# Two-layer transformer with mixed attention, memory cross-attention and gated FFN

A Trainium2 kernel in Tile, and a series of changes to it. Each change is traced through the code, then its result is given.

The kernel runs two layers on 256 rows of width 2048 as one unrolled program: `run` builds a list of weight groups, and `drive` issues their matmuls while queued generators for norms, attention heads and transposes are stepped between them. Weight blocks are loaded into `raw` tiles and split into high and low fp32r parts; each group's product is formed in PSUM and handed to its `done` callback. Most activations live in tiles of the tag `slot`, TensorE transposes go through `tp` banks, scores through `att` banks, and norm statistics into `const` tiles tagged by their name. The `const` pool is made, in lines left out, with `bufs=1`, which is one slot for each tag. The generators fix only the order in which instructions are written. The framework derives the semaphores from each tile's accesses and frees a tile's slot after its last accessor.

## The inputs

The reference program's inputs, by name, type and shape:

~~~text
x: float32 [1, 256, 2048]
mem: float32 [1, 256, 2048]
positions: int32 [1, 256]
g_mix: float32 [2, 2048]
w_in: float32 [2, 2048, 4804]
b_f: float32 [2, 4]
g_cq: float32 [2, 384]
g_ckv: float32 [2, 256]
w_uq: float32 [2, 384, 768]
w_ukv: float32 [2, 256, 1024]
sgu_ln_g: float32 [2, 512]
sgu_ln_b: float32 [2, 512]
w_s: float32 [2, 4, 128, 128]
b_s: float32 [2, 4, 128]
lam_q1: float32 [2, 64]
lam_k1: float32 [2, 64]
lam_q2: float32 [2, 64]
lam_k2: float32 [2, 64]
g_diff: float32 [2, 128]
w_o: float32 [2, 2048, 2048]
g_mem: float32 [2048]
g_cross: float32 [2, 2048]
w_cq: float32 [2, 2048, 512]
w_ck: float32 [2, 2048, 512]
w_cv: float32 [2, 2048, 512]
w_co: float32 [2, 512, 2048]
g_ffn: float32 [2, 2048]
w_gate: float32 [2, 2048, 5632]
w_up: float32 [2, 2048, 5632]
w_down: float32 [2, 5632, 2048]
g_final: float32 [2048]
~~~

## The kernel

This version passes the check below. Parts that the changes do not touch are left out, as marked.

~~~python
import math
from collections import deque
from contextlib import ExitStack
import numpy as np
import concourse.bass as bass
import concourse.tile as tile
from concourse import mybir
from concourse.masks import make_identity
F32 = mybir.dt.float32
F32R = mybir.dt.float32r
I32 = mybir.dt.int32
AF = mybir.ActivationFunctionType
ALU = mybir.AluOpType
AX = mybir.AxisListType
PSUM = bass.MemoryType.PSUM
P = 128
T = 2
S = T * P
D = 2048
L = 2
EPS = 1e-6
NC = 4
NEG = -3.0e38
FFN = 5632
NCH = FFN // 512
COLS = dict(
# ... lines 27 to 29 left out
SLOTS = 21
AHEAD = 3
LEAD = 8
O_ORDER = [4, 5, 6, 7, 12, 13, 14, 15, 0, 1, 2, 3, 8, 9, 10, 11]
RAWS = 4
POOLED = ("wco", "wo", "cq", "fk", "fv")
PI_LO = float(np.nextafter(np.float32(np.pi), np.float32(0)))
MAGIC = 1.5 * 2.0 ** 23
def _two_pi_parts():
    def cut(v, bits):
        m, e = math.frexp(v)
        return math.ldexp(math.floor(m * 2 ** bits), e - bits)
    c1 = cut(2 * math.pi, 12)
    c2 = cut(2 * math.pi - c1, 12)
    c3 = float(np.float32(2 * math.pi - c1 - c2))
    return c1, c2, c3
def _freqs():
    f = [500000.0 ** (-i / r) for r in (64, 16) for i in range(0, r, 2)]
    return np.broadcast_to(np.array(f, np.float64).astype(np.float32), (P, 40)).copy()
class Task:
    def __init__(self, gen, deps=()):
        self.gen, self.done, self.deps = gen, False, deps
    def step(self):
        if not self.done:
            try:
                next(self.gen)
            except StopIteration:
                self.done = True
    def drain(self):
        for t in self.deps:
            t.drain()
        while not self.done:
            self.step()
class Until:
    def __init__(self, task, cond):
        self.task, self.cond = task, cond
    def drain(self):
        while not self.cond():
            self.task.step()
class Split:
    def __init__(self, n):
        self.parts, self.tasks, self.lazy = [None] * n, [[] for _ in range(n)], None
        self.late = None
    def prepare(self, k):
        if self.lazy is not None:
            self.lazy[k].drain()
    def need(self, k):
        for t in self.tasks[k // 4]:
            t.drain()
        if self.late is not None and k >= 2:
            self.late.drain()
    def hi(self, k):
        return self.parts[k // 4][0][:, k % 4, :]
    def lo(self, k):
        return self.parts[k // 4][1][:, k % 4, :]
class Group:
    def __init__(self, name, blocks, ncols, xs, turned, done, ks=None, last=False, begin=None, hold=0):
        self.name, self.blocks, self.ncols, self.xs, self.turned, self.done = name, blocks, ncols, xs, turned, done
        self.ks = list(range(sum(k for _, k in blocks))) if ks is None else ks
        self.last, self.begin, self.hold = last, begin, hold
        self.ps = None
class Unit:
    def __init__(self, group, block, k0, n, i):
        self.group, self.block, self.k0, self.n, self.i = group, block, k0, n, i
class Block:
    def __init__(self, src, cols):
        self.src, self.cols, self.raw = src, cols, None
class Kernel:
    def __init__(self, ctx, tc, a, out):
        self.tc, self.nc, self.a, self.out = tc, tc.nc, a, out
        pool = lambda n, b, **k: ctx.enter_context(tc.tile_pool(name=n, bufs=b, **k))
# ... lines 101 to 111 left out
    def slot(self, name, dtype=F32, shape=(P, 4, 256)):
        return self.slots.tile(list(shape), dtype, tag="slot", name=name)
    def split_tile(self, name):
        return (self.slot(name + "_hi", F32R), self.slot(name + "_lo", F32R))
    def bank(self, name):
        return self.psa.tile([P, 512], F32, tag="att", name=name)
    def tbank(self, name):
        return self.pst.tile([P, 512], F32, tag="tp", name=name)
    def sm(self, name, n, bufs=None):
        return self.small.tile([P, n], F32, tag=f"sm_{name}", name=name, bufs=bufs)
    def soon(self, gen, deps=()):
        t = Task(gen, deps)
        self.urgent.append(t)
        return t
    def later(self, gen):
        def f():
            yield
            yield from gen
        t = Task(f())
        self.background.append(t)
        return t
    @staticmethod
    def wait(*tasks):
        while not all(t.done for t in tasks):
            yield
    def step(self):
        for t in list(self.urgent):
            t.step()
        self.urgent = [t for t in self.urgent if not t.done]
        for t in list(self.background)[:2]:
            t.step()
        self.background = deque(t for t in self.background if not t.done)
    def high(self, src, hi, scale=None):
        if scale is None:
            self.nc.scalar.copy(hi, src)
        else:
            self.nc.scalar.activation(hi, src, AF.Identity, bias=0.0, scale=scale)
    def low(self, src, hi, lo, scale=None, eng=None):
        if scale is None:
            (eng or self.nc.vector).tensor_tensor(out=lo, in0=src, in1=hi.bitcast(F32), op=ALU.subtract)
        else:
            self.nc.vector.scalar_tensor_tensor(out=lo, in0=src, scalar=scale, in1=hi.bitcast(F32), op0=ALU.mult, op1=ALU.subtract)
    def split(self, src, hi, lo, scale=None, eng=None):
        self.high(src, hi, scale)
        self.low(src, hi, lo, scale, eng)
    def split_turned(self, tv, part, j0, gains):
        n = tv.shape[1]
        for i in range(n):
            self.high(tv[:, i, :], part[0][:, j0 + i, :], gains[:, i : i + 1])
        for i in range(n):
            self.low(tv[:, i, :], part[0][:, j0 + i, :], part[1][:, j0 + i, :], gains[:, i : i + 1])
# ... lines 163 to 199 left out
    def convert(self, u):
        nc, b, nw = self.nc, u.block, u.n * u.group.ncols
        at = self.blocks_.index(b)
        while self.fetched < min(len(self.blocks_), at + RAWS):
            f = self.blocks_[self.fetched]
            f.raw = self.raw.tile([P, 2048], F32, tag="raw", name="raw")
# ... lines 206 to 214 left out
        u.hi = self.whl.tile([P, 1024], F32R, tag="whi", name="whi")
        u.lo = self.whl.tile([P, 1024], F32R, tag="wlo", name="wlo")
        self.split(b.raw[:, u.k0 * u.group.ncols : u.k0 * u.group.ncols + nw], u.hi[:, :nw], u.lo[:, :nw], eng=nc.gpsimd if u.group.name in POOLED and u.i % 4 == 0 else None)
    def operands(self, u):
        g = u.group
        if g.ps is None:
            if g.last:
                g.ps = [self.bank(g.name) for _ in range(T)]
            else:
                w = self.psw.tile([P, 2, 512], F32, tag="w", name=g.name)
# ... lines 225 to 248 left out
    def blocks(self, name, l, g=None, kper=4):
        ap = self.a[name][l] if g is None else self.a[name][l, g]
        return [(ap[b], kper) for b in range(ap.shape[0])]
    def power(self, dst, src, n):
        self.nc.gpsimd.tensor_tensor(out=dst, in0=src, in1=self.mhalf[:, :n], op=ALU.pow)
    def rms(self, sumsq, n, width, name):
        v = self.sm(name + "v", n)
        self.nc.vector.tensor_scalar(v[:], sumsq, 1.0 / width, EPS, ALU.mult, ALU.add)
        r = self.sm(name, n)
        self.power(r[:], v[:], n)
        return r
    def square_sum(self, src, acc):
        junk = self.work.tile([P, 512], F32, tag="junk", name="junk", bufs=1)
        self.nc.scalar.activation(junk[:, : src.shape[-1]], src, AF.Square, accum_out=acc)
    def new_norm(self, name):
        stats = self.const.tile([P, T * NC], F32, name=name + "st")
        return Split(NC), stats[:].rearrange("p (t c) -> p t c", t=T)
    def norm_chunk(self, st, c, g, name, early):
# ... lines 267 to 276 left out
        for b in range(2):
            tv = raw[:, 2 * b : 2 * b + 2, :] if early else self.turn(xc, 2 * b, 2, "xT")
            self.split_turned(tv, part, 2 * b, self.gains[:, g, 4 * c + 2 * b : 4 * c + 2 * b + 2])
            yield
    def finish_norm(self, stats, name, res):
        ss = self.sm(name + "ss", T)
        self.nc.vector.tensor_reduce(ss[:], stats[:], AX.X, ALU.add)
        res.append(self.rms(ss[:], T, D, name))
        yield
    def spread(self, r, name, rb):
        nc = self.nc
        dg = self.work.tile([P, S], F32, tag="diag", name="diag", bufs=1)
        for t in range(T):
            nc.vector.tensor_scalar(dg[:, t * P : (t + 1) * P], self.ident[:], r[:, t : t + 1], None, ALU.mult)
        yield
        ps = self.bank(name + "ps")
        nc.tensor.matmul(ps[:, :S], self.ones[:], dg[:], start=True, stop=True)
        nc.scalar.copy(rb[:], ps[:, :S])
    @staticmethod
    def twice(ap):
        return ap.unsqueeze(1).to_broadcast([P, 2, S])
    def out_turned(self, ps, dst, rb=None, scale=None):
        nc = self.nc
        for b in range((dst.shape[1] + 1) // 2):
# ... lines 301 to 304 left out
            if rb is None:
                nc.scalar.mul(o, i, 1.0 if scale is None else scale)
            elif scale is None:
                nc.vector.tensor_tensor(out=o, in0=i, in1=self.twice(rb[:]), op=ALU.mult)
            else:
                nc.vector.scalar_tensor_tensor(out=o, in0=i, scalar=scale, in1=self.twice(rb[:]), op0=ALU.mult, op1=ALU.mult)
    def times(self, r, scale):
        if scale is None:
            return r
        rs = self.sm("rs", T)
        self.nc.vector.tensor_scalar(rs[:], r[:], scale, None, ALU.mult)
        return rs
    def out_natural(self, ps, lo, n, dst, r=None):
        nc = self.nc
        for t in range(T):
            o, i = dst[:, t, :], ps[t][:, lo : lo + n]
            if r is None:
                nc.scalar.copy(o, i)
            else:
                nc.scalar.mul(o, i, r[:, t : t + 1])
    def turn(self, nat, j0, n, name):
        tp = self.tbank(name)
        for j in range(n):
            for t in range(T):
                self.nc.tensor.transpose(tp[:, j * S + t * P : j * S + (t + 1) * P], nat[:, t, (j0 + j) * P : (j0 + j + 1) * P], self.ident[:])
        return tp[:].rearrange("p (j s) -> p j s", j=2)[:, :n, :]
    def turn_blocks(self, nat, dst, n=4):
        src = nat.rearrange("p t (c b i) -> p t c b i", c=4, b=4)
        for i in range(16):
            a, b = i % 4, i // 4
            o = dst[32 * b : 32 * b + 32].rearrange("p c (t a j) -> p t c a j", t=T, a=4)
            self.nc.vector.transpose(o[:, :, :, a, :], src[32 * a : 32 * a + 32, :, :, b, :])
            if i % n == n - 1:
                yield
    def scores(self, pairs, name="s"):
        ps = self.bank(name)
        first = True
        for q, off, nk in ((1, 0, S), (0, S, P)):
            for n, (x, y) in enumerate(pairs):
                if x.dtype == F32R:
                    nk = S
                self.nc.tensor.matmul(ps[:, off : off + nk], x[:, q * P : (q + 1) * P], y[:, :nk], start=first, stop=(q == 0 and n == len(pairs) - 1))
                first = False
        return ps
    def soft(self, ps, name):
        nc = self.nc
        p = self.work.tile([P, 512], F32, tag="p", name=name + "p", bufs=6)
        nm = self.sm("nm", 2, bufs=4)
        sums = self.sm("sums", 2, bufs=4)
        for i, (off, nk, mask) in enumerate(((0, S, self.mask[:, :]), (S, P, self.mask[:, P:]))):
            nc.vector.tensor_tensor_reduce(
                out=p[:, off : off + nk], in0=ps[:, off : off + nk], in1=mask, scale=-1.0, scalar=3.0e38,
                op0=ALU.add, op1=ALU.min, accum_out=nm[:, i : i + 1],
            )
            nc.scalar.activation(
                p[:, off : off + nk], p[:, off : off + nk], AF.Exp, bias=nm[:, i : i + 1], scale=-1.0, accum_out=sums[:, i : i + 1],
            )
        return p, sums
    def inverse(self, sums):
        inv = self.sm("inv", 2, bufs=4)
        self.nc.vector.reciprocal(inv[:], sums[:])
        return inv
    def normalise(self, p, inv):
        for i, (off, nk) in enumerate(((0, S), (S, P))):
            self.nc.vector.tensor_scalar(p[:, off : off + nk], p[:, off : off + nk], inv[:, i : i + 1], None, ALU.mult)
    def turn_p(self, p, name):
        nc = self.nc
        ps = self.tbank(name)
        nc.tensor.transpose(ps[:, 0:P], p[:, S : S + P], self.ident[:])
        nc.tensor.transpose(ps[:, P : 2 * P], p[:, 0:P], self.ident[:])
        nc.tensor.transpose(ps[:, 2 * P : 3 * P], p[:, P : 2 * P], self.ident[:])
        pt = self.work.tile([P, 384], F32, tag="pt", name=name + "t", bufs=3)
        nc.scalar.copy(pt[:], ps[:, :384])
        return pt
    def attend(self, h, pairs, v, y, name):
        nc = self.nc
        p, sums = self.soft(self.scores(pairs, name + "s"), name)
        yield
        self.normalise(p, self.inverse(sums))
        yield
        yield
        pt = self.turn_p(p, name + "pt")
        yield
        yield
        o = self.bank(name + "o")
        nc.tensor.matmul(o[:, 0:S], v[:, 0, h * P : (h + 1) * P], pt[:, 0:S], start=True, stop=False)
        nc.tensor.matmul(o[:, P:S], v[:, 1, h * P : (h + 1) * P], pt[:, S : S + P], start=False, stop=True)
        self.split(o[:, :S], y[0][:, h, :], y[1][:, h, :])
    def attend_diff(self, h, l, dq, dk, dv, on, ss):
        nc = self.nc
        maps = [self.bank("d%ds" % (i + 1)) for i in range(2)]
        for q, off, nk in ((1, 0, S), (0, S, P)):
            for i, ps in enumerate(maps):
                r = slice(64 * i, 64 * i + 64)
                nc.tensor.matmul(ps[:, off : off + nk], dq[r, h, q * P : (q + 1) * P], dk[r, h, :nk], start=(q == 1), stop=(q == 0))
        (p1, s1), (p2, s2) = [self.soft(ps, "d%d" % (i + 1)) for i, ps in enumerate(maps)]
        yield
        yield
        self.normalise(p1, self.inverse(s1))
        c2 = self.sm("c2", 2)
        nc.vector.tensor_scalar(c2[:], self.inverse(s2)[:], self.neglam[:, l : l + 1], None, ALU.mult)
        for i, (off, nk) in enumerate(((0, S), (S, P))):
            nc.vector.scalar_tensor_tensor(out=p1[:, off : off + nk], in0=p2[:, off : off + nk], scalar=c2[:, i : i + 1], in1=p1[:, off : off + nk], op0=ALU.mult, op1=ALU.add)
        yield
        yield
        yield
        pt = self.turn_p(p1, "dpt")
        yield
        yield
        o = self.bank("do")
        hs = slice(h * P, (h + 1) * P)
        nc.tensor.matmul(o[:, 0:P], pt[:, 0:P], dv[:, 0, hs], start=True, stop=False)
        nc.tensor.matmul(o[:, P:S], pt[:, P:S], dv[:, 0, hs], start=False, stop=False)
        nc.tensor.matmul(o[:, P:S], pt[:, S : S + P], dv[:, 1, hs], start=False, stop=True)
        nc.vector.tensor_copy(on[:, :, hs], o[:, :S].rearrange("p (t d) -> p t d", t=T))
        yield
        for t in range(T):
            self.square_sum(on[:, t, hs], ss[:, 4 * t + h : 4 * t + h + 1])
    def finish_diff(self, l, heads, on, ss, y):
        nc = self.nc
        for t in heads:
            t.drain()
        lam_init = 0.8 - 0.6 * math.exp(-0.3 * l)
        rd = self.rms(ss[:], 8, P, "drms")
        nc.gpsimd.tensor_scalar(rd[:], rd[:], 1.0 - lam_init, None, ALU.mult)
        for t in range(T):
            ov = on[:, t, :].rearrange("p (h d) -> p h d", h=4)
            nc.gpsimd.tensor_tensor(out=ov, in0=ov, in1=rd[:, 4 * t : 4 * t + 4].unsqueeze(2).to_broadcast([P, 4, P]), op=ALU.mult)
        yield
        yield
        raw = self.slot("ydT")
        yield from self.turn_blocks(on[:], raw)
        for b in range(2):
            self.split(raw[:, 2 * b : 2 * b + 2, :], y[0][:, 2 * b : 2 * b + 2, :], y[1][:, 2 * b : 2 * b + 2, :], self.gsm[:, l, 5:6])
            yield
    def rope(self, x, heads, width, half, cos, sin):
        eng = self.nc.gpsimd
        xv = x.rearrange("p t (h w) -> p t h w", h=heads)
        tmp = self.slot("rope", shape=(P, 4, T, heads, half))
        x1, x2 = xv[:, :, :, 0:half], xv[:, :, :, half : 2 * half]
        c = cos.unsqueeze(2).to_broadcast([P, T, heads, half])
        s = sin.unsqueeze(2).to_broadcast([P, T, heads, half])
        m = [tmp[:, i] for i in range(4)]
        eng.tensor_tensor(out=m[0], in0=x1, in1=c, op=ALU.mult)
        eng.tensor_tensor(out=m[1], in0=x2, in1=s, op=ALU.mult)
        eng.tensor_tensor(out=m[2], in0=x1, in1=s, op=ALU.mult)
        eng.tensor_tensor(out=m[3], in0=x2, in1=c, op=ALU.mult)
        eng.tensor_tensor(out=x1, in0=m[0], in1=m[1], op=ALU.subtract)
        eng.tensor_tensor(out=x2, in0=m[2], in1=m[3], op=ALU.add)
    def constants(self):
        nc, a, c = self.nc, self.a, self.const
        self.gains = c.tile([P, 7, 16], F32, name="gains")
        nc.scalar.dma_start(self.gains[:], a["gains"])
        self.warm = c.tile([P, 1], F32, name="warm")
        self.ones = c.tile([P, P], F32, name="ones")
        nc.vector.memset(self.ones[:], 1.0)
        self.ident = c.tile([P, P], F32, name="ident")
        make_identity(nc, self.ident[:])
        self.mhalf = c.tile([P, 8], F32, name="mhalf")
        nc.vector.memset(self.mhalf[:], -0.5)
        nc.scalar.copy(self.warm[:], self.ones[:, 0:1])
    def constants_mix(self):
        nc, a, c = self.nc, self.a, self.const
        self.gsm = c.tile([P, L, 6], F32, name="gsm")
        nc.gpsimd.dma_start(self.gsm[:], a["gsm"])
        self.bf = c.tile([P, L * 4], F32, name="bf")
        nc.gpsimd.dma_start(self.bf[:], a["bf"].partition_broadcast(P))
        posi = c.tile([P, T], I32, name="posi")
        nc.gpsimd.dma_start(posi[:], a["pos"])
        fr = c.tile([P, 40], F32, name="fr")
        nc.gpsimd.dma_start(fr[:], a["freqs"])
        lq = self.work.tile([1, L, 4, 64], F32, tag="lq", name="lq", bufs=1)
        nc.gpsimd.dma_start(lq[:].rearrange("p l i d -> p (l i d)"), a["lam"])
        self.mask = c.tile([P, S], F32, name="mask")
        nc.gpsimd.memset(self.mask[:], 0.0)
        nc.gpsimd.affine_select(out=self.mask[:, P:], in_=self.mask[:, P:], compare_op=ALU.is_ge, fill=NEG, base=0, pattern=[[-1, P]], channel_multiplier=1)
        self.upper = c.tile([P, 3 * P], F32, name="upper")
        nc.gpsimd.memset(self.upper[:, 0:P], 0.0)
        nc.gpsimd.memset(self.upper[:, P:], 1.0)
        nc.gpsimd.affine_select(out=self.upper[:, P : 2 * P], in_=self.upper[:, P : 2 * P], compare_op=ALU.is_ge, fill=0.0, base=0, pattern=[[1, P]], channel_multiplier=-1)
        for _ in range(8):
            yield
        self.pick = c.tile([P, 6], F32, name="pick")
# ... lines 488 to 491 left out
        dots = c.tile([1, L, 2], F32, name="dots")
        lj = c.tile([1, 64], F32, name="lj")
# ... lines 494 to 496 left out
        ex = c.tile([1, L, 2], F32, name="ex")
        nc.scalar.activation(ex[:], dots[:], AF.Exp)
        yield
        nl = c.tile([1, L], F32, name="nl")
# ... lines 501 to 504 left out
        yield
        ps = self.bank("lam")
        nc.tensor.matmul(ps[:, :L], self.ones[0:1, :], nl[:], start=True, stop=True)
        self.neglam = c.tile([P, L], F32, name="neglam")
        nc.scalar.copy(self.neglam[:], ps[:, :L])
        pos = c.tile([P, T], F32, name="pos")
        nc.vector.tensor_copy(pos[:], posi[:])
        ang = c.tile([P, T, 40], F32, name="ang")
        for t in range(T):
            nc.vector.tensor_scalar(ang[:, t, :], fr[:], pos[:, t : t + 1], None, ALU.mult)
        kk = c.tile([P, T, 40], F32, name="kk")
        c1, c2, c3 = _two_pi_parts()
        for f in (2.0 ** 20, 2.0 ** 10, 1.0):
            nc.vector.tensor_scalar(kk[:], ang[:], 1.0 / (2 * math.pi * f), MAGIC, ALU.mult, ALU.add)
            nc.vector.tensor_scalar(kk[:], kk[:], MAGIC, None, ALU.subtract)
            for cc in (c1, c2, c3):
                nc.vector.scalar_tensor_tensor(out=ang[:], in0=kk[:], scalar=-cc * f, in1=ang[:], op0=ALU.mult, op1=ALU.add)
            yield
        nc.vector.tensor_scalar(ang[:], ang[:], PI_LO, -PI_LO, ALU.min, ALU.max)
        self.sin = c.tile([P, T, 40], F32, name="sin")
        self.cos = c.tile([P, T, 40], F32, name="cos")
# ... lines 526 to 530 left out
        nc.scalar.activation(self.cos[:], kk[:], AF.Sin)
    def latent(self, nat, w, nk, off, l, name, xs):
        nc = self.nc
        ss = self.sm(name + "ss", T)
        for t in range(T):
            self.square_sum(nat[:, t, :], ss[:, t : t + 1])
        rc = self.rms(ss[:], T, w, name + "r")
        for _ in range(3):
# ... lines 539 to 543 left out
        part = xs.parts[0]
        for b in range((nk + 1) // 2):
            n = min(2, nk - 2 * b)
            tv = self.turn(nat, 2 * b, n, name + "tp")
            self.split_turned(tv, part, 2 * b, self.gsm[:, l, off + 2 * b : off + 2 * b + n])
            yield
    def gates(self, z, rows):
# ... lines 551 to 559 left out
        lf2 = self.work.tile([P, T, 4, 32], F32, tag="lf2", name="lf2", bufs=1)
# ... lines 561 to 584 left out
    def diff_operand(self, nat, dst, n):
        self.rope(nat, 8, 64, 8, self.cos[:, :, 32:40], self.sin[:, :, 32:40])
        yield
        yield
        yield from self.turn_blocks(nat, dst, n)
# ... lines 590 to 603 left out
    def gate_weights(self, l, wsT, bs, lnw):
        nc, a = self.nc, self.a
        nc.gpsimd.dma_start(wsT[:], a["w_sT"][l])
        nc.gpsimd.dma_start(bs[:], a["b_s"][l])
        nc.gpsimd.dma_start(lnw[:].rearrange("p i d -> p (i d)"), a["ln"][l].partition_broadcast(P))
        yield
        yield
        nc.gpsimd.affine_select(out=wsT[:], in_=wsT[:], compare_op=ALU.is_ge, fill=0.0, base=0, pattern=[[0, 4], [1, P]], channel_multiplier=-1)
    def gate_norm(self, v, lnw):
        nc = self.nc
        for t in range(T):
# ... lines 615 to 619 left out
            nc.vector.tensor_scalar(ve[:], mv[:, 1:2], EPS, None, ALU.add)
            rs = self.sm("lnr", 1)
            self.power(rs[:], ve[:], 1)
            yield
            nc.vector.tensor_scalar(v[:, t, :], v[:, t, :], mv[:, 0:1], rs[:], ALU.subtract, ALU.mult)
            nc.gpsimd.tensor_tensor(out=v[:, t, :], in0=v[:, t, :], in1=lnw[:, 0, :], op=ALU.mult)
            nc.gpsimd.tensor_tensor(out=v[:, t, :], in0=v[:, t, :], in1=lnw[:, 1, :], op=ALU.add)
            yield
    def gate_mix(self, u, v, wsT, bs, y):
        nc = self.nc
        for t in range(T):
            mx = self.bank("mx")
            for g in range(4):
                hs = slice(g * P, (g + 1) * P)
                nc.tensor.matmul(mx[:, hs], wsT[:, g, :], v[:, t, hs], start=(g == 0), stop=(g == 3))
            for g in range(4):
                hs = slice(g * P, (g + 1) * P)
                nc.vector.scalar_tensor_tensor(out=u[:, t, hs], in0=mx[:, hs], scalar=bs[:, g : g + 1], in1=u[:, t, hs], op0=ALU.add, op1=ALU.mult)
        yield
        raw = self.slot("ysT")
        yield from self.turn_blocks(u[:], raw)
        for b in range(2):
            self.split(raw[:, 2 * b : 2 * b + 2, :], y[0][:, 2 * b : 2 * b + 2, :], y[1][:, 2 * b : 2 * b + 2, :])
            yield
    def mixers(self, l, norm, st, mem):
        y = Split(4)
        s = {}
        hT, rr = norm[0], norm[2]
        cqT, ckvT = Split(1), Split(1)
        def out_dq(ps):
            yield from self.wait(norm[3], self.ready)
            done_turned("dq", 64.0 ** -0.5, self.diff_operand)(ps)
        def done_dq(ps):
            s["dq0"] = self.soon(out_dq(ps), [norm[3], self.ready])
        def done_m1(ps):
            s["dq0"].drain()
# ... lines 656 to 674 left out
        def done_turned(name, scale, turn):
            def f(ps):
                nat = self.slot(name, shape=(P, T, 512))
                self.out_natural(ps, 0, 512, nat, self.times(rr[0], scale))
                s[name] = self.slot(name + "T")
                s["t" + name] = self.soon(turn(nat[:], s[name], 2))
            return f
        def done_latent(name, scale=None):
            def f(ps):
                s[name] = self.slot(name)
                t = s["t" + name] = self.soon(self.out_turned(ps, s[name], None, scale))
                t.drain()
            return f
        def done_uqr(ps):
            s["qr"] = self.slot("qr", shape=(P, T, 256))
            for t in range(T):
                self.nc.scalar.mul(s["qr"][:, t, :], ps[t][:, :256], 192.0 ** -0.5)
            s["qrT"] = self.slot("qrT", shape=(P, 2, S))
            s["rot"] = self.soon(self.mla_rotary(s["qr"], s["qrT"], s["kr"], s["krT"]))
        def done_uv(ps):
            s["lv"] = self.slot("lv", shape=(P, T, 512))
            self.out_natural(ps, 0, 512, s["lv"])
            y.parts[1] = self.split_tile("ym")
            def head(h):
                yield from self.wait(s["rot"], s["tuqn"], s["tukn"])
                yield
                b = (h % 2) * 64
                pairs = [(s["uqn"][:, h, :], s["ukn"][:, h, :]), (s["qrT"][b : b + 64, h // 2, :], s["krT"][b : b + 64, :])]
                yield from self.attend(h, pairs, s["lv"], y.parts[1], "m")
            y.tasks[1] = [self.later(head(h)) for h in range(4)]
        def done_dv(ps):
            dv = self.slot("dv", shape=(P, T, 512))
            self.out_natural(ps, 0, 512, dv, rr[0])
            def all_heads():
                on = self.slot("on", shape=(P, T, 512))
                ss = self.sm("dss", 8, bufs=1)
                yield from self.wait(s["tdq"], s["tdk"])
                heads = [Task(self.attend_diff(h, l, s["dq"], s["dk"], dv, on, ss)) for h in range(4)]
                i = 0
                while not heads[-1].done:
                    for t in heads[: i // 3 + 1]:
                        t.step()
                    i += 1
                    yield
                y.parts[3] = self.split_tile("yd")
                yield from self.finish_diff(l, heads, on, ss, y.parts[3])
            y.tasks[3] = [self.later(all_heads())]
        def done_fv(ps):
# ... lines 723 to 725 left out
            def head(h):
                yield from self.wait(s["gates"], s["tfq"], s["tfk"])
                yield
                rows = s["rows"][32 * h : 32 * h + 4]
                yield from self.attend(h, [(rows[:, 1, :], rows[:, 0, :]), (s["fq"][:, h, :], s["fk"][:, h, :])], fv, y.parts[0], "f")
            y.tasks[0] = [self.later(head(h)) for h in range(4)]
        def done_v(ps):
# ... lines 733 to 740 left out
        def done_u(ps):
# ... lines 742 to 745 left out
            def mix():
                s["gw"].drain()
                s["gn"].drain()
                yield from self.gate_mix(u, s["v"], s["ws"], s["bs"], y.parts[2])
            y.tasks[2] = [self.soon(mix())]
        def group(name, turned, done):
            return Group(name, self.blocks("w_" + name, l), COLS[name][1] - COLS[name][0], hT, turned, done)
        def up(name, xs, kper, ncols, turned, done):
            return Group(name, self.blocks("w_" + name, l, kper=kper), ncols, xs, turned, done)
        yield group("dq", False, done_dq)
        yield group("m1", False, done_m1)
# ... lines 757 to 767 left out
        yield group("u", False, done_u)
        for c in range(NC):
            yield Group("wo", self.blocks("w_o", l, c), 512, y, False, self.into_x(c, st, 1 + 3 * l, "cT", c < NC - 1), O_ORDER, begin=mem if c == NC - 1 else None, hold=0 if c else 4)
    def into_x(self, c, st=None, g=None, name=None, early=False):
        def f(ps):
            for t in range(T):
                x = self.x[c][:, t, :]
                self.nc.vector.tensor_tensor(out=x, in0=ps[t][:], in1=x, op=ALU.add)
            if st is not None:
                st[0].tasks[c] = [self.soon(self.norm_chunk(st, c, g, name, early))]
                if c == NC - 1:
                    self.norm_after(st)
        return f
    def norm_after(self, st):
        chunks = [t for c in st[0].tasks for t in c]
        def f():
            while st[4] < NC:
                yield
            yield
            yield from self.finish_norm(st[1], "rn", st[2])
        st[3] = self.soon(f(), chunks)
    def norm(self, name):
        xs, stats = self.new_norm(name)
        return [xs, stats, [], None, 0]
    def take(self, m, xs, k, g):
        part, j = xs.parts[k // 4], k % 4
        self.split(m[:, j, :], part[0][:, j, :], part[1][:, j, :], self.gains[:, g, k : k + 1])
    def squares(self, m, c, acc):
        nc = self.nc
        nc.scalar.square(m[:], m[:])
        yield
        add = lambda o, a, b: nc.gpsimd.tensor_tensor(out=o, in0=a, in1=b, op=ALU.add)
        add(m[:, 0:2, :], m[:, 0:2, :], m[:, 2:4, :])
        add(acc[:] if c == 0 else m[:, 0, :], m[:, 0, :], m[:, 1, :])
        if c:
            add(acc[:], acc[:], m[:, 0, :])
    def from_squares(self, acc, res, r):
        ps = self.bank("ss")
        for t in range(T):
            self.nc.tensor.matmul(ps[:, t : t + 1], acc[:, t * P : (t + 1) * P], self.ones[:, 0:1], start=(t == 0), stop=(t == T - 1))
        v = self.sm("ssv", T)
        self.nc.vector.tensor_scalar(v[:], ps[:, 0:T], 1.0 / D, EPS, ALU.mult, ALU.add)
        self.power(r[:], v[:], T)
        res.append(r)
        yield
    def memory(self, xs, acc):
        def fetch(c):
            m = self.slot("memT")
            self.nc.gpsimd.dma_start(m[:].rearrange("p j s -> p (j s)"), self.a["memT"][c])
            return m
# ... lines 818 to 832 left out
    def memory_rms(self, acc, taken, res):
        while not taken.done:
            yield
        yield
        yield from self.from_squares(acc, res, self.const.tile([P, T], F32, name="memr"))
        rb = self.const.tile([P, S], F32, name="memrb")
        yield from self.spread(res[0], "memr", rb)
        res.append(rb)
    def start_memory(self, l, memT, mres):
        def f():
            acc = self.const.tile([P, S], F32, name="macc") if l == 0 else None
            t = self.soon(self.memory(memT, acc))
            for c in range(NC):
                memT.tasks[c] = [Until(t, lambda c=c: memT.taken > c)]
            if l == 0:
                memT.rms = self.soon(self.memory_rms(acc, t, mres), [t])
        return f
    def attend_memory(self, before, q, kT, h, p_out):
        nc = self.nc
        yield from self.wait(*before)
        if h < 2:
            yield
# ... lines 855 to 859 left out
        p = self.work.tile([P, 512], F32, tag="p", name="cp", bufs=6)
# ... lines 861 to 872 left out
        nc.scalar.copy(p_out, tp[:])
    def cross(self, l, norm, st, memT, mres):
        s = {}
        y, cT = Split(1), norm[0]
        def out_q(ps):
            nat = self.slot("cq", shape=(P, T, 512))
            self.out_natural(ps, 0, 512, nat, self.times(norm[2][0], 128.0 ** -0.5))
            s["q"] = self.slot("cqT")
            yield
            yield from self.turn_blocks(nat[:], s["q"])
        def done_q(ps):
            norm[3].drain()
            s["tq"] = self.soon(out_q(ps))
        def done_k(ps):
            if l == 0:
                memT.rms.drain()
            kT = self.slot("ckT")
            s["tk"] = self.soon(self.out_turned(ps, kT, mres[1]))
            s["p"] = [self.slot("cpT", shape=(P, 2, 512)) for _ in range(2)]
            s["heads"] = [self.later(self.attend_memory((s["tq"], s["tk"]), s["q"], kT, h, s["p"][h // 2][:, h % 2, :])) for h in range(4)]
        def out_v(ps, hh):
# ... lines 894 to 899 left out
            for t in s["heads"][2 * hh : 2 * hh + 2]:
                t.drain()
            o = self.bank("co")
            for i in range(2):
                h = 2 * hh + i
                for kt in range(2):
                    self.nc.tensor.matmul(o[:, i * S : (i + 1) * S], v[:, kt, h * P : (h + 1) * P], s["p"][hh][:, i, kt * S : (kt + 1) * S], start=(i == 0 and kt == 0), stop=(i == 1 and kt == 1))
            ov = o[:].rearrange("p (i s) -> p i s", i=2)
            self.split(ov, y.parts[0][0][:, 2 * hh : 2 * hh + 2, :], y.parts[0][1][:, 2 * hh : 2 * hh + 2, :])
        def done_v(hh):
            def f(ps):
                s["tv%d" % hh] = self.soon(out_v(ps, hh))
                if hh == 1:
                    y.tasks[0] = [s["tv0"]]
                    y.late = s["tv1"]
            return f
        yield Group("cq", self.blocks("w_cq", l), 512, cT, False, done_q)
        yield Group("ck", self.blocks("w_ck", l), 512, memT, True, done_k)
        for hh in range(2):
            yield Group("cv", self.blocks("w_cv", l, hh, 8), 256, memT, False, done_v(hh))
        for c in range(NC):
            yield Group("wco", self.blocks("w_co", l, c), 512, y, False, self.into_x(c, st, 2 + 3 * l, "fT"), hold=0 if c else 1)
    def ffn(self, l, norm, st):
        nc, a, fT = self.nc, self.a, norm[0]
        s = {}
        def done_gate(ps):
            norm[3].drain()
            r = norm[2][0]
            s["g"] = self.slot("silu", shape=(P, T, 512))
            for t in range(T):
                nc.scalar.activation(s["g"][:, t, :], ps[t], AF.Silu, bias=0.0, scale=r[:, t : t + 1])
        def out_up(ps, g, part):
            r = norm[2][0]
            for t in range(T):
                nc.vector.scalar_tensor_tensor(out=g[:, t, :], in0=ps[t], scalar=r[:, t : t + 1], in1=g[:, t, :], op0=ALU.mult, op1=ALU.mult)
            yield
            raw = self.slot("hidT")
            yield from self.turn_blocks(g, raw)
            for b in range(2):
                self.split(raw[:, 2 * b : 2 * b + 2, :], part[0][:, 2 * b : 2 * b + 2, :], part[1][:, 2 * b : 2 * b + 2, :])
                yield
        def done_up(hid, j):
            def f(ps):
                hid.parts[j] = self.split_tile("hid")
                hid.tasks[j] = [self.soon(out_up(ps, s["g"], hid.parts[j]))]
            return f
        for j0, j1 in ((0, 6), (6, NCH)):
            hid = Split(j1 - j0)
            for j in range(j0, j1):
                yield Group("gate", self.blocks("w_gate", l, j), 512, fT, False, done_gate)
                yield Group("up", self.blocks("w_up", l, j), 512, fT, False, done_up(hid, j - j0))
            for c in range(NC):
                w = [(a["w_down"][l, c, b], 4) for b in range(j0, j1)]
                if j1 < NCH:
                    done = self.into_x(c)
                elif l + 1 < L:
                    done = self.into_x(c, st, 3 * (l + 1), "hT", c < NC - 1)
                else:
                    done = self.final(c, st[1])
                yield Group("down", w, 512, hid, False, done, last=(l == L - 1 and j1 == NCH and c == NC - 1))
    def final(self, c, stats):
        nc = self.nc
        def add(ps, t):
            x = self.x[c][:, t, :]
            nc.vector.tensor_tensor(out=x, in0=ps[t][:], in1=x, op=ALU.add)
            self.square_sum(x, stats[:, t, c : c + 1])
            return x, self.gf[c // 2][:, (c % 2) * 512 : (c % 2 + 1) * 512]
        def whole(ps):
# ... lines 968 to 974 left out
        def finish(ps, t):
            xc, g = add(ps, t)
            ss = self.sm("rfinss", 1)
            nc.vector.tensor_reduce(ss[:], stats[:, t, :], AX.X, ALU.add)
            r = self.rms(ss[:], 1, D, "rfin")
            for i in (0, 1, 2, 3):
                x = self.x[i][:, t, :]
                if i == 1 or (i == 0 and t == 0):
                    nc.scalar.mul(x, x, r[:])
                elif i == 2 and t == 0:
                    nc.gpsimd.tensor_scalar(x, x, r[:], None, ALU.mult)
                elif i == 3:
                    nc.vector.scalar_tensor_tensor(out=x, in0=x, scalar=r[:], in1=g, op0=ALU.mult, op1=ALU.mult)
                else:
                    nc.vector.tensor_scalar(x, x, r[:], None, ALU.mult)
                nc.sync.dma_start(self.out[t * P : (t + 1) * P, i * 512 : (i + 1) * 512], x)
        return finish if c == NC - 1 else whole
    def run(self):
        nc, a = self.nc, self.a
        self.constants()
        self.x = [self.xpool.tile([P, T, 512], F32, name=f"x{c}") for c in range(NC)]
        norm = self.norm("n0")
        hT, res = norm[0], norm[2]
        acc = self.const.tile([P, S], F32, name="xacc")
        xT = [self.slot("xT") for _ in range(NC)]
        def fetch(c):
            def f(i):
                nc.sync.dma_start(xT[c][:, i, :], a["xT"][c, :, i * S : (i + 1) * S])
            return f
        def first(k):
            if k % 4 == 0:
                hT.parts[k // 4] = self.split_tile("hT")
            self.take(xT[k // 4], hT, k, 0)
            yield
        def setup():
            for c in range(NC):
                while not hT.lazy[4 * c + 3].done:
                    yield
                yield from self.squares(xT[c], c, acc)
                nc.sync.dma_start(self.x[c][:], a["x"][:, c * 512 : (c + 1) * 512].rearrange("(t p) d -> p t d", p=P))
            yield
            yield
            yield
            yield from self.from_squares(acc, res, self.const.tile([P, T], F32, name="xr"))
        self.with_block = {c: fetch(c) for c in range(NC)}
        hT.lazy = [Task(first(k)) for k in range(4 * NC)]
        norm[3] = self.soon(setup(), hT.lazy)
        self.ready = self.soon(self.constants_mix())
        groups, mres = [], []
        for l in range(L):
            after = self.norm("n1")
            memT = Split(NC)
            groups += self.mixers(l, norm, after, self.start_memory(l, memT, mres))
            norm, after = after, self.norm("n2")
            groups += self.cross(l, norm, after, memT, mres)
            norm, after = after, self.norm("n0")
            groups += self.ffn(l, norm, after)
            norm = after
        self.drive(groups)
def _pack(w, kper=4):
    lead, (k, n) = w.shape[:-2], w.shape[-2:]
    w = w.reshape(lead + (k // (P * kper), kper, P, n))
    w = np.swapaxes(w, -3, -2)
    return np.ascontiguousarray(w.reshape(lead + (k // (P * kper), P, kper * n)))
def _groups(w, width=512):
    l, k, n = w.shape
    return w.reshape(l, k, n // width, width).transpose(0, 2, 1, 3)
def _ktiles(w, order):
    l, g, k, n = w.shape
    return w.reshape(l, g, k // P, P, n)[:, :, order].reshape(l, g, k, n)
def _layout(i):
# ... lines 1046 to 1063 left out
    a["x"] = f["x"].reshape(S, D)
    for name, key in (("xT", "x"), ("memT", "mem")):
        a[name] = f[key].reshape(S, NC, 4, P).transpose(1, 3, 2, 0).reshape(NC, P, 4 * S)
    a["pos"] = np.ascontiguousarray(f["positions"].reshape(T, P).T)
    a["freqs"] = _freqs()
# ... lines 1069 to 1079 left out
def _build(arrays):
    import concourse.bacc as bacc
    nc = bacc.Bacc("TRN2", target_bir_lowering=False, num_devices=1)
    aps = {n: nc.dram_tensor(f"in_{n}", v.shape, mybir.dt.from_np(v.dtype), kind="ExternalInput").ap() for n, v in arrays.items()}
    out = nc.dram_tensor("out_0", (S, D), F32, kind="ExternalOutput").ap()
# ... lines 1085 to 1089 left out
def kernel(**inputs):
    from concourse.bass_utils import run_bass_kernel_spmd
    arrays = _layout(inputs)
    nc = _build(arrays)
    r = run_bass_kernel_spmd(nc, [{f"in_{n}": v for n, v in arrays.items()}], core_ids=[0])
    return r.results[0]["out_0"].reshape(1, S, D)
~~~

## The check

Each version is built for the chip and then run in the instruction-level simulator with its race detector on. The run must end, and the outputs must be finite and agree with the reference within bounds. A version can fail by a data race (a PSUM bank conflict among them), a semaphore race, a deadlock, NaN or inf, wrong values, a read of memory that it has not written, or a refusal by the build. The simulator fills memory that was never written with NaN and refuses most reads of bytes that still belong to an earlier tile. Tile gives a tile its slot at its first write; tiles of one tag take their slots in the order in which the code first writes them, while other ready work may be reordered; a deadlock over slots is found when the kernel is built.

## Change 1, to the kernel above

~~~diff
--- before.py
+++ after.py
@@ -463,6 +463,9 @@
         self.mhalf = c.tile([P, 8], F32, name="mhalf")
         nc.vector.memset(self.mhalf[:], -0.5)
         nc.scalar.copy(self.warm[:], self.ones[:, 0:1])
+        idle = self.tbank("idle")
+        for i in range(7):
+            nc.tensor.matmul(idle[:, :P], self.ones[:], self.ones[:], start=(i == 0), stop=(i == 6))
     def constants_mix(self):
         nc, a, c = self.nc, self.a, self.const
         self.gsm = c.tile([P, L, 6], F32, name="gsm")
~~~

The change adds seven matmuls of `self.ones` by itself into a new `tp` bank, `idle`, at the end of `constants`; nothing reads the result. Two things are to be checked: whether the `idle` tile gives its `tp` slot back to later `tbank` tiles although no instruction reads it, and whether `self.ones` is fully written before the matmuls read it.

`idle` takes its `tp` slot at the first of seven matmuls, which all write `idle[:, :P]`: 128 fp32 columns, 512 bytes of one bank. These seven are its only accessors. A tile is released when all of its accessors have finished, and no reader is required for that, so the seventh matmul ends its life and the slot goes to a later `tbank` tile.

What stays in the bank is not consumed by the `tp` users whose writes are printed. `turn_p` writes columns 0 to 383 with three transposes and copies exactly `ps[:, :384]`; `turn` returns only columns its transposes wrote. The written-bits left on columns 0 to 127 are no new state for this tag, since an fp32 transpose sets them too (the Trainium skill, "PSUM — Partial Sum Buffer").

`nc.vector.memset(self.ones[:], 1.0)` fills the whole [P, P] tile and precedes the loop in `constants`. Both operands are `self.ones[:]`, so every matmul carries a tracked dependency on that memset and waits for it across engines. The later `nc.scalar.copy(self.warm[:], self.ones[:, 0:1])` only reads `self.ones`.

Verdict: it passes the check.

Result: the version passed the check.

## Change 2, on top of change 1

This one passes the check and is taken as given; some later changes start from it.

~~~diff
--- before.py
+++ after.py
@@ -451,8 +451,9 @@
         eng.tensor_tensor(out=m[3], in0=x2, in1=c, op=ALU.mult)
         eng.tensor_tensor(out=x1, in0=m[0], in1=m[1], op=ALU.subtract)
         eng.tensor_tensor(out=x2, in0=m[2], in1=m[3], op=ALU.add)
-    def constants(self):
+    def constants(self, first):
         nc, a, c = self.nc, self.a, self.const
+        nc.scalar.dma_start(first, a["xT"][0, :, 0:S])
         self.gains = c.tile([P, 7, 16], F32, name="gains")
         nc.scalar.dma_start(self.gains[:], a["gains"])
         self.warm = c.tile([P, 1], F32, name="warm")
@@ -994,7 +995,8 @@
         return finish if c == NC - 1 else whole
     def run(self):
         nc, a = self.nc, self.a
-        self.constants()
+        xT = [self.slot("xT") for _ in range(NC)]
+        self.constants(xT[0][:, 0, :])
         self.x = [self.xpool.tile([P, T, 512], F32, name=f"x{c}") for c in range(NC)]
         norm = self.norm("n0")
         hT, res = norm[0], norm[2]
~~~

## Change 3, to the kernel above

~~~diff
--- before.py
+++ after.py
@@ -366,7 +366,7 @@
         return inv
     def normalise(self, p, inv):
         for i, (off, nk) in enumerate(((0, S), (S, P))):
-            self.nc.vector.tensor_scalar(p[:, off : off + nk], p[:, off : off + nk], inv[:, i : i + 1], None, ALU.mult)
+            self.nc.scalar.mul(p[:, off : off + nk], p[:, off : off + nk], inv[:, i : i + 1])
     def turn_p(self, p, name):
         nc = self.nc
         ps = self.tbank(name)
@@ -400,9 +400,9 @@
         (p1, s1), (p2, s2) = [self.soft(ps, "d%d" % (i + 1)) for i, ps in enumerate(maps)]
         yield
         yield
-        self.normalise(p1, self.inverse(s1))
+        inv = self.inverse(s1)
         c2 = self.sm("c2", 2)
-        nc.vector.tensor_scalar(c2[:], self.inverse(s2)[:], self.neglam[:, l : l + 1], None, ALU.mult)
+        nc.vector.scalar_tensor_tensor(out=c2[:], in0=self.inverse(s2)[:], scalar=self.neglam[:, l : l + 1], in1=s1[:], op0=ALU.mult, op1=ALU.mult)
         for i, (off, nk) in enumerate(((0, S), (S, P))):
             nc.vector.scalar_tensor_tensor(out=p1[:, off : off + nk], in0=p2[:, off : off + nk], scalar=c2[:, i : i + 1], in1=p1[:, off : off + nk], op0=ALU.mult, op1=ALU.add)
         yield
@@ -411,12 +411,13 @@
         pt = self.turn_p(p1, "dpt")
         yield
         yield
-        o = self.bank("do")
+        o = self.tbank("do")
         hs = slice(h * P, (h + 1) * P)
         nc.tensor.matmul(o[:, 0:P], pt[:, 0:P], dv[:, 0, hs], start=True, stop=False)
         nc.tensor.matmul(o[:, P:S], pt[:, P:S], dv[:, 0, hs], start=False, stop=False)
         nc.tensor.matmul(o[:, P:S], pt[:, S : S + P], dv[:, 1, hs], start=False, stop=True)
-        nc.vector.tensor_copy(on[:, :, hs], o[:, :S].rearrange("p (t d) -> p t d", t=T))
+        for t in range(T):
+            nc.scalar.mul(on[:, t, hs], o[:, t * P : (t + 1) * P], inv[:, 1 - t : 2 - t])
         yield
         for t in range(T):
             self.square_sum(on[:, t, hs], ss[:, 4 * t + h : 4 * t + h + 1])
@@ -697,6 +698,7 @@
             y.parts[1] = self.split_tile("ym")
             def head(h):
                 yield from self.wait(s["rot"], s["tuqn"], s["tukn"])
+                yield
                 yield
                 b = (h % 2) * 64
                 pairs = [(s["uqn"][:, h, :], s["ukn"][:, h, :]), (s["qrT"][b : b + 64, h // 2, :], s["krT"][b : b + 64, :])]
~~~

The change moves `normalise` to ScalarE, defers the `s1` normalisation in `attend_diff` to the output, puts `do` in a `tp` bank and adds a yield. Two things are to be checked: whether four `inv` slots suffice while `inv` is held until `do` is read, given the first-write order of `tp` tiles, and whether `c2` and `inv[:, 1 - t : 2 - t]` give each query tile its own normaliser.

`all_heads` starts head h in pass 3h and steps it once a pass. `inv` is written in a head's third step and read in its eighth, so it lives in passes 3h+2 to 3h+7: 2 to 7, 5 to 10, 8 to 13. Two overlap at most. `self.inverse(s2)` is consumed on its own line, and `attend` uses its `inv` within one step; either adds one, which makes three of four slots. Head 0's `do` in pass 7 precedes head 1's `turn_p` in pass 8. `do`, the `turn_p` bank and the banks of the printed `turn` calls are each written and read within one step, so none of these `tp` tiles waits for later code, and `inv` is released.

`soft` puts query tile 1 in column 0 and tile 0 in column 1. `turn_p` moves `p[:, S : S + P]`, tile 0, to `pt[:, 0:P]`, so `o[:, 0:P]` is tile 0 and t = 0 selects `inv[:, 1:2]`; t = 1 selects `inv[:, 0:1]`. Column by column `c2` is neglam · s1 / s2. Scaling p1 + c2 · p2 by 1/s1 gives p1/s1 + neglam · p2/s2, the intended difference.

Verdict: it passes the check.

Result: the version passed the check.

## Change 4, on top of change 2

~~~diff
--- before.py
+++ after.py
@@ -998,13 +998,13 @@
         xT = [self.slot("xT") for _ in range(NC)]
         self.constants(xT[0][:, 0, :])
         self.x = [self.xpool.tile([P, T, 512], F32, name=f"x{c}") for c in range(NC)]
-        norm = self.norm("n0")
+        norm = self.norm("nx")
+        stats = norm[1]
         hT, res = norm[0], norm[2]
-        acc = self.const.tile([P, S], F32, name="xacc")
-        xT = [self.slot("xT") for _ in range(NC)]
         def fetch(c):
             def f(i):
-                nc.sync.dma_start(xT[c][:, i, :], a["xT"][c, :, i * S : (i + 1) * S])
+                if c or i:
+                    nc.sync.dma_start(xT[c][:, i, :], a["xT"][c, :, i * S : (i + 1) * S])
             return f
         def first(k):
             if k % 4 == 0:
@@ -1012,15 +1012,21 @@
             self.take(xT[k // 4], hT, k, 0)
             yield
         def setup():
+            while not hT.lazy[-1].done:
+                yield
             for c in range(NC):
-                while not hT.lazy[4 * c + 3].done:
-                    yield
-                yield from self.squares(xT[c], c, acc)
                 nc.sync.dma_start(self.x[c][:], a["x"][:, c * 512 : (c + 1) * 512].rearrange("(t p) d -> p t d", p=P))
-            yield
-            yield
-            yield
-            yield from self.from_squares(acc, res, self.const.tile([P, T], F32, name="xr"))
+            for _ in range(3):
+                yield
+            for c in range(NC):
+                for t in range(T):
+                    self.square_sum(self.x[c][:, t, :], norm[1][:, t, c : c + 1])
+                yield
+            rs = []
+            yield from self.finish_norm(norm[1], "rn", rs)
+            r = self.const.tile([P, T], F32, name="xr")
+            nc.vector.tensor_copy(r[:], rs[0][:])
+            res.append(r)
         self.with_block = {c: fetch(c) for c in range(NC)}
         hT.lazy = [Task(first(k)) for k in range(4 * NC)]
         norm[3] = self.soon(setup(), hT.lazy)
~~~

The change computes the first norm from the loaded `self.x` chunks, using `square_sum` and `finish_norm`, and drops the second `xT` list. Two things are to be checked: whether `norm[1]`, when `setup` runs, names a stats tile whose slot no other norm needs before its last use, and whether `xT[0][:, 0, :]` is loaded by `constants` alone before `take` reads it.

`self.soon(setup(), hT.lazy)` only queues the generator; its body is stepped once `self.drive(groups)` is called, after the layer loop. `norm` is a variable of `run`, and the loop ends each layer with `norm = after`. When `setup` evaluates `norm[1]`, `norm` is the list of layer 1's `self.norm("n0")`; the `nx` tile in `stats` is unused.

Both layers call `self.norm("n0")`, so their statistics share the tag `n0st`, and `const` keeps one slot per tag. `setup` writes layer 1's tile first and takes the slot. That tile's last accessors stand in `final`, at the end of layer 1, so it is not freed before then. Layer 0's `n0` tile needs the slot so that `finish_norm(st[1], "rn", st[2])` can give layer 1 its `rr[0]`. `final` needs layer 1's result, which needs `rr[0]`: the holder waits for the waiter. Weight blocks behind it stay in their `raw` tiles.

The `xT` place holds: one list remains, `constants` loads columns 0 to S into the tile that `take` reads, and `fetch` skips only that slice.

Verdict: it deadlocks.

Result: the version deadlocked.

~~~text
DeadlockException: Deadlock detected!
Tile raw_8626 (needed by I-8627, InstDMACopy from kernel.py::211) is waiting for a slot of tag 'raw' (without tag= or offset=, a tile's tag is its name) of pool 'raw' (bufs=4); all of that tag's slots are held by raw_8473, raw_8513, raw_8549, raw_8583.
Tile n0st_120 (needed by I-8606, InstActivation from kernel.py::262) is waiting for a slot of tag 'n0st' (without tag= or offset=, a tile's tag is its name) of pool 'const' (bufs=1); all of that tag's slots are held by n0st_123.
If the tiles on a line above must be live at the same time, raise bufs= for their tag or give some of them another tag.
  line 1104, in kernel: nc = _build(arrays)
  line 1096, in _build: with tile.TileContext(nc) as tc:
~~~

## Change 5, on top of change 2

~~~diff
--- before.py
+++ after.py
@@ -464,9 +464,6 @@
         self.mhalf = c.tile([P, 8], F32, name="mhalf")
         nc.vector.memset(self.mhalf[:], -0.5)
         nc.scalar.copy(self.warm[:], self.ones[:, 0:1])
-        idle = self.tbank("idle")
-        for i in range(7):
-            nc.tensor.matmul(idle[:, :P], self.ones[:], self.ones[:], start=(i == 0), stop=(i == 6))
     def constants_mix(self):
         nc, a, c = self.nc, self.a, self.const
         self.gsm = c.tile([P, L, 6], F32, name="gsm")
@@ -998,13 +995,12 @@
         xT = [self.slot("xT") for _ in range(NC)]
         self.constants(xT[0][:, 0, :])
         self.x = [self.xpool.tile([P, T, 512], F32, name=f"x{c}") for c in range(NC)]
-        norm = self.norm("n0")
+        norm = self.norm("nx")
         hT, res = norm[0], norm[2]
-        acc = self.const.tile([P, S], F32, name="xacc")
-        xT = [self.slot("xT") for _ in range(NC)]
         def fetch(c):
             def f(i):
-                nc.sync.dma_start(xT[c][:, i, :], a["xT"][c, :, i * S : (i + 1) * S])
+                if c or i:
+                    nc.sync.dma_start(xT[c][:, i, :], a["xT"][c, :, i * S : (i + 1) * S])
             return f
         def first(k):
             if k % 4 == 0:
@@ -1012,15 +1008,21 @@
             self.take(xT[k // 4], hT, k, 0)
             yield
         def setup():
+            while not hT.lazy[-1].done:
+                yield
             for c in range(NC):
-                while not hT.lazy[4 * c + 3].done:
-                    yield
-                yield from self.squares(xT[c], c, acc)
                 nc.sync.dma_start(self.x[c][:], a["x"][:, c * 512 : (c + 1) * 512].rearrange("(t p) d -> p t d", p=P))
-            yield
-            yield
-            yield
-            yield from self.from_squares(acc, res, self.const.tile([P, T], F32, name="xr"))
+            for _ in range(3):
+                yield
+            for c in range(NC):
+                for t in range(T):
+                    self.square_sum(self.x[c][:, t, :], norm[1][:, t, c : c + 1])
+                yield
+            rs = []
+            yield from self.finish_norm(norm[1], "rn", rs)
+            r = self.const.tile([P, T], F32, name="xr")
+            nc.vector.tensor_copy(r[:], rs[0][:])
+            res.append(r)
         self.with_block = {c: fetch(c) for c in range(NC)}
         hT.lazy = [Task(first(k)) for k in range(4 * NC)]
         norm[3] = self.soon(setup(), hT.lazy)
~~~

The change removes the `idle` matmuls and the second `xT` list, and computes the first norm from `self.x` with `square_sum` and `finish_norm`. Two things are to be checked: whether the load in `constants` and those in `fetch` together fill every `xT` slice that `take` reads, and whether the stats tile `norm[1]` names when `setup` runs can hold its slot until its last use without blocking another norm.

One `xT` list remains. `constants` loads slice 0 of tile 0 from `a["xT"][0, :, 0:S]`, and `f(i)` loads every other pair under `if c or i:`. One load plus fifteen gives the sixteen slices that tasks k = 0 to 15 read as tile `k // 4`, slice `k % 4`. Each is a tracked write of the tile that `take` reads, so this place holds.

`setup` reads `norm[1]` inside a generator that is queued by `soon` and stepped under `self.drive(groups)`. By then the loop has rebound `norm` to the list of the second `self.norm("n0")`, the one whose statistics `final` fills. Its tile has the tag `n0st`, as has the tile of the first `self.norm("n0")`, and `const` has one slot for that tag.

The eight `square_sum` calls of `setup` claim the slot for the tile of `final`, which keeps it until the `tensor_reduce` in `finish`. The other tile must be written before `norm_after` can give layer 1 its factor, and it finds zero slots free. `finish` lies behind layer 1, layer 1 behind that factor, and the factor behind the slot. The circle is closed.

Verdict: it deadlocks.

Result: the version deadlocked.

~~~text
DeadlockException: Deadlock detected!
Tile raw_8618 (needed by I-8619, InstDMACopy from kernel.py::211) is waiting for a slot of tag 'raw' (without tag= or offset=, a tile's tag is its name) of pool 'raw' (bufs=4); all of that tag's slots are held by raw_8465, raw_8505, raw_8541, raw_8575.
Tile n0st_112 (needed by I-8598, InstActivation from kernel.py::262) is waiting for a slot of tag 'n0st' (without tag= or offset=, a tile's tag is its name) of pool 'const' (bufs=1); all of that tag's slots are held by n0st_115.
If the tiles on a line above must be live at the same time, raise bufs= for their tag or give some of them another tag.
  line 1100, in kernel: nc = _build(arrays)
  line 1092, in _build: with tile.TileContext(nc) as tc:
~~~

## Change 6, on top of change 2

~~~diff
--- before.py
+++ after.py
@@ -1012,15 +1012,21 @@
             self.take(xT[k // 4], hT, k, 0)
             yield
         def setup():
+            while not hT.lazy[-1].done:
+                yield
             for c in range(NC):
-                while not hT.lazy[4 * c + 3].done:
-                    yield
-                yield from self.squares(xT[c], c, acc)
                 nc.sync.dma_start(self.x[c][:], a["x"][:, c * 512 : (c + 1) * 512].rearrange("(t p) d -> p t d", p=P))
-            yield
-            yield
-            yield
-            yield from self.from_squares(acc, res, self.const.tile([P, T], F32, name="xr"))
+            for _ in range(3):
+                yield
+            for c in range(NC):
+                for t in range(T):
+                    self.square_sum(self.x[c][:, t, :], norm[1][:, t, c : c + 1])
+                yield
+            rs = []
+            yield from self.finish_norm(norm[1], "rn", rs)
+            r = self.const.tile([P, T], F32, name="xr")
+            nc.vector.tensor_copy(r[:], rs[0][:])
+            res.append(r)
         self.with_block = {c: fetch(c) for c in range(NC)}
         hT.lazy = [Task(first(k)) for k in range(4 * NC)]
         norm[3] = self.soon(setup(), hT.lazy)
~~~

The change rewrites `setup` to load `self.x` after all `hT.lazy` tasks and to compute the first norm with `square_sum` and `finish_norm`. Two things are to be checked: whether `res` receives `r`, computed from fully loaded `self.x` chunks, before `rr[0]` is used, and whether the stats tile that `norm[1]` names when `setup` runs can be written then without holding a slot another norm needs first.

`res` is bound once, to `norm[2]` of the first list, which `mixers` receives for layer 0. `setup` loads four chunks of `self.x`, and each of eight `square_sum` calls depends on its chunk's DMA. `r` is appended after `finish_norm`. `out_dq` waits for `norm[3]`, the `setup` task, before `done_turned` uses `rr[0]`, and `done_m1` drains that task. This place holds.

The body of `setup` is stepped under `self.drive(groups)`, after the layer loop has ended on `norm = after` twice. There `norm[1]` is the statistics tile of the last `self.norm("n0")`, the one passed to `final`. The name gives the tag `n0st`, with one slot in `const`. The tile made by the first call is never written and takes none; layer 0's and layer 1's are both needed.

`setup` takes the slot for layer 1's tile, whose last reads are in `final`. Layer 0's tile then waits, so `norm_after` cannot finish the norm that feeds layer 1. Without it layer 1 yields no sums for `final`, and the slot is never freed. The build finds no way forward.

Verdict: it deadlocks.

Result: the version deadlocked.

~~~text
DeadlockException: Deadlock detected!
Tile raw_8632 (needed by I-8633, InstDMACopy from kernel.py::211) is waiting for a slot of tag 'raw' (without tag= or offset=, a tile's tag is its name) of pool 'raw' (bufs=4); all of that tag's slots are held by raw_8479, raw_8519, raw_8555, raw_8589.
Tile n0st_125 (needed by I-8612, InstActivation from kernel.py::262) is waiting for a slot of tag 'n0st' (without tag= or offset=, a tile's tag is its name) of pool 'const' (bufs=1); all of that tag's slots are held by n0st_128.
If the tiles on a line above must be live at the same time, raise bufs= for their tag or give some of them another tag.
  line 1104, in kernel: nc = _build(arrays)
  line 1096, in _build: with tile.TileContext(nc) as tc:
~~~
